# A change to a kernel

A Trainium2 kernel in raw Bass. Each change is traced through the code before it is run; then its result is given, and at the end why.

## The inputs

From the reference program:

~~~python
D_MODEL = 1024
BATCH = 1
SEQ = 512
DEPTH = 2
PLE_DIM = 256
HEAD_DIM = 64
CHUNK = 128
A_HEADS = 4
A_WIDTH = A_HEADS * HEAD_DIM
B_HEADS = 6
B_WIDTH = B_HEADS * HEAD_DIM
RET_THETA = 10000.0
C_HEADS = 6
C_KV_HEADS = 2
C_GROUP = C_HEADS // C_KV_HEADS
C_WIDTH = C_HEADS * HEAD_DIM
C_KV_WIDTH = C_KV_HEADS * HEAD_DIM
WINDOW = 128
ROPE_THETA = 500000.0
ROPE_DIM = HEAD_DIM // 4
MIX_WIDTH = A_WIDTH + B_WIDTH + C_WIDTH
IN_SIZES = (A_WIDTH, A_WIDTH, B_WIDTH, B_WIDTH, B_WIDTH, B_WIDTH, C_WIDTH, C_KV_WIDTH, C_KV_WIDTH)
IN_WIDTH = 2 * A_WIDTH + 4 * B_WIDTH + C_WIDTH + 2 * C_KV_WIDTH
D_FF = ((8 * D_MODEL + 3 * 256 - 1) // (3 * 256)) * 256
EPS = 1e-6
NEG_INF = -1e30
kernel_name = 'hymba_style_gmlp_retention_swa_hybrid'
_drawn_inputs = setup_inputs
def setup_inputs(seed: int = 0) -> dict:
    key = jax.random.key(seed)
    ks = jax.random.split(key, 19)
    f32 = jnp.float32
    def nrm(k, shape, scale):
        return jax.random.normal(k, shape, f32) * scale
    def gain(k, shape):
        return 1.0 + 0.1 * jax.random.normal(k, shape, f32)
    return {
        'x': nrm(ks[0], (BATCH, SEQ, D_MODEL), 1.0),
        'p': nrm(ks[1], (DEPTH, BATCH, SEQ, PLE_DIM), 1.0),
        'norm_mix_pre': gain(ks[2], (DEPTH, D_MODEL)),
        'w_in': nrm(ks[3], (DEPTH, D_MODEL, IN_WIDTH), D_MODEL ** -0.5),
        'gmlp_ln_w': gain(ks[4], (DEPTH, A_WIDTH)),
        'gmlp_ln_b': nrm(ks[5], (DEPTH, A_WIDTH), 0.02),
        'gmlp_ws': nrm(ks[6], (DEPTH, A_HEADS, CHUNK, CHUNK), CHUNK ** -0.5),
        'gmlp_bs': 1.0 + nrm(ks[7], (DEPTH, A_HEADS, CHUNK), 0.1),
        'ret_gn_w': gain(ks[8], (DEPTH, B_WIDTH)),
        'attn_sinks': nrm(ks[9], (DEPTH, C_HEADS), 0.5),
        'w_out': nrm(ks[10], (DEPTH, MIX_WIDTH, D_MODEL), MIX_WIDTH ** -0.5),
        'norm_mix_post': gain(ks[11], (DEPTH, D_MODEL)),
        'norm_ffn_pre': gain(ks[12], (DEPTH, D_MODEL)),
        'w_ffn_in': nrm(ks[13], (DEPTH, D_MODEL, 2 * D_FF), D_MODEL ** -0.5),
        'w_ffn_out': nrm(ks[14], (DEPTH, D_FF, D_MODEL), D_FF ** -0.5),
        'norm_ffn_post': gain(ks[15], (DEPTH, D_MODEL)),
        'w_ple_gate': nrm(ks[16], (DEPTH, D_MODEL, D_MODEL), D_MODEL ** -0.5),
        'w_ple_proj': nrm(ks[17], (DEPTH, PLE_DIM, D_MODEL), PLE_DIM ** -0.5),
        'ple_norm': gain(ks[18], (DEPTH, D_MODEL)),
    }
def setup_inputs(seed=0):
    import zlib
    import numpy as np
    out = dict(_drawn_inputs(seed))
    spreads = {}
    factors = {'gmlp_ln_b': 6.022, 'attn_sinks': 3.251}
    for name, (base, spread) in spreads.items():
        noise = np.random.default_rng([zlib.crc32(name.encode()), seed]).standard_normal(out[name].shape)
        drawn = base * np.exp(spread * noise) if base else spread * noise
        out[name] = jnp.asarray(drawn.astype(out[name].dtype))
    for name, factor in factors.items():
        out[name] = (out[name] * factor).astype(out[name].dtype)
    return out
~~~

## The kernel

This version passes the check below. Parts that the changes do not touch are left out, as marked.

~~~python
import numpy as np
import concourse.bass as bass
from concourse import mybir
F32 = mybir.dt.float32
F32R = mybir.dt.float32r
BF16 = mybir.dt.bfloat16
I32 = mybir.dt.int32
ALU = mybir.AluOpType
ACT = mybir.ActivationFunctionType
AX = mybir.AxisListType
P = 128
D = 1024
S = 512
TILES = S // P
KD = D // P
HD = 64
A_HEADS = 4
B_HEADS = 6
C_HEADS = 6
BW = B_HEADS * HD
AW = A_HEADS * HD
FF = 2816
FCH = FF // P
PLE = 256
EPS = 1e-6
NEG = -1e30
SLOTS = 3
RAWS = 3
PIECE = 1024
GROUPS = {
# ... lines 31 to 38 left out
GNAMES = list(GROUPS)
def plan_strips():
    strips = []
    for g, (_, width) in GROUPS.items():
        n = 1 if width == 256 else 2
        strips += [("in", g, i) for i in range(n)]
    strips += [("out", None, i) for i in (3, 2, 1, 0)]
    strips += [("ffn", None, j) for j in range(FCH)]
    strips += [("fo", None, i) for i in range(FCH // 2)]
    strips += [("ple", None, 0)]
    strips += [("gate", None, i) for i in range(4)]
    return strips
STRIPS = plan_strips()
NS = len(STRIPS)
SIDX = {s: i for i, s in enumerate(STRIPS)}
def plan_mixers():
    at = {}
    def put(u, *e):
        at.setdefault(u, []).append(e)
# ... lines 58 to 60 left out
        for step, name in ((0, "swa_cur"), (1, "swa_prev"), (4, "swa_PT"), (6, "swa_o"), (9, "swa_yT")):
            put(u + step, name, c)
        u = 34 + 4 * c
        for step, name in ((0, "ret_T"), (2, "ret_sc"), (3, "ret_o")):
# ... lines 65 to 71 left out
def plan_schedule(depth):
# ... lines 73 to 76 left out
    layer = 0
    def add(*e, lay=None):
        ev.append((layer if lay is None else lay, e))
    def mm(strip, m, lay=None):
        add("mm", strip, m, lay=lay)
    def close(strip):
        add("conv", SIDX[strip] + SLOTS)
    def tail(pair, renew, after):
# ... lines 85 to 102 left out
    for layer in range(depth):
# ... lines 104 to 202 left out
ACT_EVAC = ["ckv", "cq", "bv", "a", "bg"]
DVE_EVAC = ["bk", "bq"]
POSTS = ["mix", "ffn", "ple"]
TSTAGES = ["mix", "ffn", "gate"]
# ... lines 207 to 209 left out
    def angles(half, theta):
        inv = (1.0 / (f(theta) ** (np.arange(half, dtype=f) / f(half)))).astype(f)
        a = (pos[:, None] * inv[None, :]).astype(f).reshape(TILES, P, half).transpose(1, 0, 2)
        return np.cos(a).astype(f).reshape(P, -1), np.sin(a).astype(f).reshape(P, -1)
# ... lines 214 to 225 left out
TABLE_COLS = {}
# ... lines 227 to 231 left out
TABLE_W = _at
def build_trunk(nc, depth, x_in, p_t, pre_mix, w_in, ln_w, ln_b, ws_t, bs_t, gn_w, sinks, w_out,
                post_mix, pre_ffn, w_ffn_in, w_ffn_out, post_ffn, w_gate, w_ple, ple_norm,
                table, later, out):
    KB = 1024
    BASE = (nc.sbuf_base + 31) // 32 * 32
    def place(name, shape, dt, kb):
        return nc.alloc_sbuf_tensor_at(name, shape, dt, offset=BASE + int(kb * KB))
# ... lines 240 to 260 left out
    bv = place("bv", [P, TILES, BW], F32, 86)
# ... lines 262 to 294 left out
    def T_(name):
        a, b = TABLE_COLS[name]
        return tab[:, a:b]
    tiny_at = [0]
    def small(n):
        a = tiny_at[0]
        tiny_at[0] += n
        return tiny[:, a:a + n]
# ... lines 303 to 322 left out
    rvt = small(6)
    s_v, s_o, v_shift, v_sum = ([decay[:, m, i, :] for m in range(TILES)] for i in range(4))
    gmu = small(4)
    gvar = small(4)
    gvt = small(4)
    gr = [small(4) for _ in range(2)]
    banks = [nc.alloc_psum_tensor(f"bank{i}", [P, 512], F32) for i in range(8)]
    sems = {}
    def sem(name):
        sems[name] = nc.alloc_semaphore(name)
        return sems[name]
# ... lines 334 to 338 left out
    params_loaded = sem("params_loaded")
    ws_loaded = sem("ws_loaded")
    post_w_loaded = sem("post_w_loaded")
    pre_w_loaded = sem("pre_w_loaded")
    mix_col_loaded = sem("mix_col_loaded")
    ple_w_loaded = sem("ple_w_loaded")
    p_loaded = sem("p_loaded")
    stored = sem("stored")
    hi_ready = sem("hi_ready")
    lo_ready = sem("lo_ready")
    mm_done = sem("mm_done")
    x_T = sem("x_T")
    h_hi_ready = sem("h_hi_ready")
    h_lo_ready = sem("h_lo_ready")
    post_sq = sem("post_sq")
    post_r = sem("post_r")
    x_new = sem("x_new")
    ple_ready = sem("ple_ready")
    pre_sq = sem("pre_sq")
    pre_r = sem("pre_r")
    xn_ready = sem("xn_ready")
    evac_act = sem("evac_act")
    evac_dve = sem("evac_dve")
    ck_roped = sem("ck_roped")
    cq_roped = sem("cq_roped")
    b_roped = sem("b_roped")
    v_summed = sem("v_summed")
    v_shifted = sem("v_shifted")
    state_zero = sem("state_zero")
    swa_T = sem("swa_T")
    swa_cT = sem("swa_cT")
    swa_cur = sem("swa_cur")
    swa_S = sem("swa_S")
    swa_prev = sem("swa_prev")
    swa_m = sem("swa_m")
    swa_exp = sem("swa_exp")
    swa_PT = sem("swa_PT")
    swa_PTm = sem("swa_PTm")
    swa_o = sem("swa_o")
    swa_yr = sem("swa_yr")
    ret_T = sem("ret_T")
    ret_kqT = sem("ret_kqT")
    ret_sc = sem("ret_sc")
    ret_scm = sem("ret_scm")
    ret_o = sem("ret_o")
    ret_kv = sem("ret_kv")
    ret_state = sem("ret_state")
    ret_oread = sem("ret_oread")
    ret_v = sem("ret_v")
    ret_r = sem("ret_r")
    ret_yr = sem("ret_yr")
    y_T = sem("y_T")
    y_hi_ready = sem("y_hi_ready")
    y_lo_ready = sem("y_lo_ready")
    ws_ready = sem("ws_ready")
# ... lines 394 to 409 left out
    order_mm = {(layer, *e[1:]): i for i, (layer, e) in enumerate(
        [entry for entry in schedule if entry[1][0] == "mm"])}
    last_use = {layer * NS + SIDX[strip]: i for (layer, strip, _), i in order_mm.items()}
    order_yT = []
    for layer, e in schedule:
        if e[0] in ("swa_yT", "ret_yT", "gmlp_yT"):
            order_yT += [(layer, e)] * (2 if e[0] == "gmlp_yT" else 1)
    def y_count(layer, e):
        return len(order_yT) - order_yT[::-1].index((layer, e))
    order_T = [(layer, *e[1:]) for layer, e in schedule if e[0] == "T"]
    def t_count(layer, stage, m, half=1):
        return 2 * order_T.index((layer, stage, m)) + half + 1
    order_post = [(layer, *e[1:]) for layer, e in schedule if e[0] == "post"]
    def post_count(layer, stage, m):
        return order_post.index((layer, stage, m)) + 1
    def post_used(n):
        layer, stage, m = order_post[n - 1]
        if stage == "ple":
            return ple_ready, layer * TILES + m + 1
        return x_new, x_count(layer, stage, m)
    def x_count(layer, stage, m):
        return layer * 3 * TILES + TSTAGES.index(stage) * TILES + m + 1
    def pre_count(layer, stage, m):
        return layer * 2 * TILES + (TILES if stage == "ffn" else 0) + m + 1
    def xn_count(layer, m):
        return layer * TILES + m + 1
    def mm_count(layer, strip, m):
        return order_mm[(layer, strip, m)] + 1
    def used_count(g):
        return last_use[g] + 1
    def group_final(gname):
        n = 1 if GROUPS[gname][1] == 256 else 2
        return ("in", gname, n - 1)
    def evac(layer, gname, m):
        if gname in ACT_EVAC:
            return evac_act, layer * 4 * len(ACT_EVAC) + 4 * ACT_EVAC.index(gname) + m + 1
        return evac_dve, layer * 4 * len(DVE_EVAC) + 4 * DVE_EVAC.index(gname) + m + 1
    def pieces(g):
        layer, (kind, name, i) = g // NS, STRIPS[g % NS]
        def view(w, k0, kn, c0, cn):
            return w[layer, k0 * P:(k0 + kn) * P, c0:c0 + cn].rearrange("(k p) c -> p k c", p=P)
        if kind == "in":
            c0, width = GROUPS[name]
            kn = KD // (1 if width == 256 else 2)
            return [view(w_in, i * kn + j * kn // 2, kn // 2, c0, width) for j in range(2)]
        if kind == "ffn":
            return [view(w_ffn_in, 0, KD, j * FF + i * P, P) for j in range(2)]
        w = {"out": w_out, "fo": w_ffn_out, "gate": w_gate, "ple": w_ple}[kind]
        return [view(w, 2 * i + j, 1, 0, D) for j in range(2)]
    def piece_size(g):
        kind, name, _ = STRIPS[g % NS]
        return GROUPS[name][1] * (4 if GROUPS[name][1] == 256 else 2) if kind == "in" else PIECE
    def in_parts(g, j):
        kind, name, i = STRIPS[g % NS]
        n = piece_size(g)
        if kind == "out" and 2 <= 2 * i + j < 5:
            return [(slice(0, n), gn_col[:, 2 * i + j - 2:2 * i + j - 1])]
        if kind != "in":
            return [(slice(0, n), None)]
        width = GROUPS[name][1]
        kn = n // width
        k0 = (i * 2 + j) * kn
        return [(slice(k * width, (k + 1) * width), mix_col[:, k0 + k:k0 + k + 1]) for k in range(kn)]
    def swa_bank(c, g):
        return banks[4 + 2 * (c % 2) + g]
    def ret_y_bank(c):
        return banks[7] if c < TILES - 1 else banks[5]
    with nc.Block() as block:
        @block.sync
        def _(sp):
            def load_x(m):
                sp.dma_start(x[:, m, :], x_in[m * P:(m + 1) * P, :]).then_inc(x_loaded[m], 16)
# ... lines 482 to 484 left out
            for g in range(depth * NS):
                layer, s = divmod(g, NS)
                if s == 3:
                    if layer:
                        sp.wait_ge(mm_done, used_count((layer - 1) * NS + SIDX[("gate", None, 0)]))
                        sp.wait_ge(x_new, x_count(layer - 1, "ffn", 3))
                    sp.dma_start(wsT[:], ws_t[layer]).then_inc(ws_loaded, 16)
# ... lines 492 to 503 left out
                if s == SIDX[("ple", None, 0)]:
                    sp.wait_ge(mm_done, used_count(layer * NS + SIDX[("fo", None, 5)]))
                    sp.dma_start(ple_w[:], ple_norm[layer:layer + 1, :].partition_broadcast(P)).then_inc(ple_w_loaded, 16)
                    if layer + 1 < depth:
# ... lines 508 to 517 left out
                        load_x(1)
                    if q == 2:
                        load_x(2)
                        sp.dma_start(tab[:, P:TABLE_W], table[:, P:TABLE_W]).then_inc(table_loaded, 16)
                        load_x(3)
                        sp.dma_start(later_m[:], later).then_inc(consts_loaded, 16)
            for m in range(TILES):
                sp.wait_ge(x_new, x_count(depth - 1, "gate", m))
                sp.dma_start(out[m * P:(m + 1) * P, :], x[:, m, :]).then_inc(stored, 16)
            sp.wait_ge(stored, 16 * TILES)
        @block.tensor
        def _(pe):
            def mm3(out_ap, a_hi, a_lo, b_hi, b_lo, start, stop):
                pe.matmul(out_ap, a_hi, b_hi, start=start, stop=False, skip_group_check=True)
                pe.matmul(out_ap, a_hi, b_lo, start=False, stop=False, skip_group_check=True)
                return pe.matmul(out_ap, a_lo, b_hi, start=False, stop=stop, skip_group_check=True)
            def ts(m):
                return slice(m * P, (m + 1) * P)
            def mm_in(layer, g, strip, m):
                _, name, i = strip
                width = GROUPS[name][1]
                n = 1 if width == 256 else 2
                kn = KD // n
                if i == 0:
                    gi = GNAMES.index(name)
                    if gi:
                        pe.wait_ge(*evac(layer, GNAMES[gi - 1], m))
                    else:
                        pe.wait_ge(h_lo_ready, t_count(layer, "mix", m))
                hi = w_hi[g % SLOTS][:, 0:kn * width].rearrange("p (k c) -> p k c", k=kn)
                lo = w_lo[g % SLOTS][:, 0:kn * width].rearrange("p (k c) -> p k c", k=kn)
                for k in range(kn):
                    if k % (kn // 2) == 0:
                        pe.wait_ge(lo_ready, 2 * g + 1 + k // (kn // 2))
                    kk = i * kn + k
                    last = mm3(banks[m][:, 0:width], h_hi[:, kk, ts(m)], h_lo[:, kk, ts(m)],
                               hi[:, k, :], lo[:, k, :], kk == 0, kk == KD - 1)
                return last
            def mm_rows(a_hi, a_lo, k0, g, m, first, final):
                for k in range(2):
                    for half in range(2):
                        c = slice(k * D + half * 512, k * D + half * 512 + 512)
                        last = mm3(banks[2 * m + half][:, :], a_hi[:, k0 + k, ts(m)], a_lo[:, k0 + k, ts(m)],
                                   w_hi[g % SLOTS][:, c], w_lo[g % SLOTS][:, c],
                                   first and k == 0, final and k == 1)
                return last
            def mm_ffn(layer, g, strip, m):
                j = strip[2]
                cols = slice(0, S) if m is None else slice(m * S // 2, (m + 1) * S // 2)
                for part in range(2):
                    for k in range(KD):
                        c = slice(part * PIECE + k * P, part * PIECE + (k + 1) * P)
                        last = mm3(banks[2 * (j % 4) + part][:, cols], w_hi[g % SLOTS][:, c],
                                   w_lo[g % SLOTS][:, c], h_hi[:, k, cols], h_lo[:, k, cols],
                                   k == 0, k == KD - 1)
                return last
            def block_of(layer, strip, m):
                g = layer * NS + SIDX[strip]
                kind, _, i = strip
                if kind != "in":
                    pe.wait_ge(lo_ready, 2 * (g + 1))
                if kind == "in":
                    last = mm_in(layer, g, strip, m)
                elif kind == "out":
                    if i == 3:
                        if m < 2:
                            pe.wait_ge(*evac(layer, GNAMES[-1], 2 * m + 1))
                        if m == 2:
                            pe.wait_ge(y_lo_ready, y_count(layer, ("ret_yT", 3)))
# ... lines 587 to 591 left out
                elif kind == "ffn":
                    if m is not None:
                        pe.wait_ge(h_lo_ready, t_count(layer, "ffn", max(2 * m + 1, i)))
                    else:
                        if i >= 4:
                            pe.wait_ge(mid_lo_ready, layer * FCH + i - 3)
                        else:
                            pe.wait_ge(h_lo_ready, t_count(layer, "ffn", 3))
                    last = mm_ffn(layer, g, strip, m)
                elif kind == "fo":
                    if i == 0:
# ... lines 603 to 610 left out
                else:
                    if i == 0:
                        pe.wait_ge(ple_ready, layer * TILES + m + 1)
                    last = mm_rows(h_hi, h_lo, 2 * i, g, m, i == 0, i == 3)
                last.then_inc(mm_done, 1)
            def transposes(layer, stage, m):
                src = x[:, m, :]
# ... lines 618 to 633 left out
            def rows(g):
                return slice(HD * g, HD * (g + 1))
            pe.wait_ge(ident_loaded, 16)
            for layer, e in schedule:
# ... lines 638 to 670 left out
                elif kind == "swa_PT":
                    c = e[1]
                    pe.wait_ge(swa_exp, layer * TILES + c + 1)
                    for hh in range(C_HEADS):
                        last = pe.transpose(swa_bank(c, hh // 3)[:, (hh % 3) * P:(hh % 3 + 1) * P],
                                            prob[c % 2][:, hh, :], T_("ident"))
                    last.then_inc(swa_PT, 1)
                elif kind == "swa_o":
                    c = e[1]
                    pe.wait_ge(swa_PTm, layer * TILES + c + 1)
                    for hh in range(C_HEADS):
                        o = swa_bank(c, 0)[:, hh * HD:(hh + 1) * HD]
                        g = hh // 3
                        last = pe.matmul(o, ptl[c % 2][:, hh, :], cv[:, c, rows(g)], start=True, stop=(c == 0),
                                         skip_group_check=True)
                        if c:
                            last = pe.matmul(o, ptu[c % 2][:, hh, :], cv[:, c - 1, rows(g)], start=False,
                                             stop=True, skip_group_check=True)
                    last.then_inc(swa_o, 1)
# ... lines 690 to 695 left out
                                            T_("ident"))
                    last.then_inc(y_T, 1)
                elif kind == "ret_T":
                    c = e[1]
                    pe.wait_ge(b_roped, layer * 2 * TILES + TILES + c + 1)
                    if c:
                        pe.wait_ge(ret_oread, layer * TILES + c)
                        pe.wait_ge(ret_state, layer * 3 + c)
                    else:
                        pe.wait_ge(y_lo_ready, y_count(layer, ("swa_yT", 2)))
                    for i, src in enumerate((bk, bq)):
                        for j in range(3):
                            last = pe.transpose(banks[4 + i][:, j * P:(j + 1) * P],
                                                src[:, c, j * P:(j + 1) * P], T_("ident"))
                    last.then_inc(ret_T, 1)
                elif kind == "ret_sc":
                    c = e[1]
                    pe.wait_ge(ret_kqT, layer * TILES + c + 1)
                    for j in range(3):
                        for g in range(2):
                            last = pe.matmul(banks[4 + g][:, j * P:(j + 1) * P], kqT[rows(g), 0, j, :],
                                             kqT[rows(g), 1, j, :], start=True, stop=True,
                                             skip_group_check=True)
                    last.then_inc(ret_sc, 1)
                elif kind == "ret_o":
                    c = e[1]
                    pe.wait_ge(ret_scm, layer * TILES + c + 1)
                    if c == 0:
                        pe.wait_ge(evac_act, evac(layer, "bv", 3)[1])
                    else:
                        pe.wait_ge(ret_state, layer * 3 + c)
                    for j in range(3):
                        if c:
                            pe.matmul(banks[4][:, j * P:(j + 1) * P], kqT[:, 1, j, :], state[:, j, :],
                                      start=True, stop=False, skip_group_check=True)
                        for g in range(2):
                            cols = slice(j * P + g * HD, j * P + (g + 1) * HD)
                            last = pe.matmul(banks[4][:, cols], scm[:, g, j, :], bv[:, c, cols],
                                             start=(c == 0), stop=True, skip_group_check=True)
                    last.then_inc(ret_o, 1)
                    if c < TILES - 1:
                        for j in range(3):
                            last = pe.matmul(banks[5][:, j * P:(j + 1) * P], bk[:, c, j * P:(j + 1) * P],
                                             bv[:, c, j * P:(j + 1) * P], start=True, stop=True,
                                             skip_group_check=True)
                        last.then_inc(ret_kv, 1)
                elif kind == "ret_yT":
                    c = e[1]
                    pe.wait_ge(ret_yr, layer * TILES + c + 1)
                    if c == 0:
                        pe.wait_ge(y_lo_ready, y_count(layer, ("swa_yT", 3)))
                    elif c < TILES - 1:
                        pe.wait_ge(y_lo_ready, y_count(layer, ("ret_yT", c - 1)))
                    for k in range(3):
                        last = pe.transpose(ret_y_bank(c)[:, k * P:(k + 1) * P], ret_y[:, c, k * P:(k + 1) * P],
                                            T_("ident"))
                    last.then_inc(y_T, 1)
                elif kind == "gmlp_mix":
                    pe.wait_ge(gm_vn, layer * TILES + TILES)
                    pe.wait_ge(ws_ready, layer + 1)
                    pe.wait_ge(y_lo_ready, y_count(layer, ("ret_yT", 2)))
                    for hh in range(A_HEADS):
                        col = (hh % 2) * TILES * HD
                        last = pe.matmul(banks[6 + hh // 2][:, col:col + TILES * HD], wsT[:, hh, :],
                                         vn[:, :, hh * HD:(hh + 1) * HD], start=True, stop=True,
                                         skip_group_check=True)
                    last.then_inc(gm_mix, 1)
# ... lines 763 to 770 left out
        def _(act):
            def y_split(layer, e, bank, dst):
                n = y_count(layer, e)
                act.wait_ge(y_T, n)
                act.activation(dst, bank, ACT.Copy).then_inc(y_hi_ready, 1)
            def conv(g):
                if g >= depth * NS:
                    return
                n = piece_size(g)
                if g >= SLOTS:
                    act.wait_ge(mm_done, used_count(g - SLOTS))
                for j in range(2):
                    q = 2 * g + j
# ... lines 784 to 788 left out
                    for cols, col in in_parts(g, j):
                        last = act.activation(w_hi[g % SLOTS][:, j * n + cols.start:j * n + cols.stop],
                                              raw[q % RAWS][:, cols], ACT.Copy,
                                              scale=1.0 if col is None else col)
                    last.then_inc(hi_ready, 1)
            squares = [0, 0]
            def after_squares():
                if squares[0]:
                    act.wait_ge(pre_sq, squares[0])
                if squares[1]:
                    act.wait_ge(post_sq, squares[1])
# ... lines 800 to 813 left out
            def split_T(layer, stage, m):
                for half in range(2):
                    dst = h_hi[:, 4 * half:4 * half + 4, m * P:(m + 1) * P]
                    act.wait_ge(x_T, t_count(layer, stage, m, half))
                    src = banks[2 * m + half][:, :].rearrange("p (k t) -> p k t", k=4)
                    act.activation(dst, src, ACT.Copy).then_inc(h_hi_ready, 1)
            for layer, e in schedule:
                kind = e[0]
# ... lines 822 to 825 left out
                elif kind == "post":
                    _, stage, m = e
                    n = post_count(layer, stage, m)
                    strip = {"mix": ("out", None, 0), "ffn": ("fo", None, FCH // 2 - 1),
                             "ple": ("ple", None, 0)}[stage]
                    act.wait_ge(mm_done, mm_count(layer, strip, m))
                    if n > 2:
                        act.wait_ge(post_r, n - 2)
# ... lines 834 to 839 left out
                    if stage == "ffn" and m == 0:
                        act.wait_ge(p_loaded, 16 * (layer + 1))
                        act.activation(p_hi[:], p_raw[:], ACT.Copy).then_inc(p_hi_ready, 1)
                elif kind == "pre":
                    pre(layer, e[1], e[2])
                elif kind == "gated":
                    m = e[1]
                    act.wait_ge(mm_done, mm_count(layer, ("gate", None, 3), m))
                    if m or layer:
                        act.wait_ge(x_new, x_count(layer, "gate", m) - 1)
                    act.activation(sig[:, 0:512], banks[2 * m][:, :], ACT.Sigmoid)
                    act.activation(sig[:, 512:D], banks[2 * m + 1][:, :], ACT.Sigmoid).then_inc(sig_ready, 1)
                elif kind == "mid":
                    j = e[1]
                    act.wait_ge(mm_done, mm_count(layer, ("ffn", None, j), 1 if j < 3 else None))
                    if j or layer:
                        act.wait_ge(prod_ready, layer * FCH + j)
# ... lines 857 to 860 left out
                    act.activation(mid_hi[:, j, :], banks[2 * (j % 4) + 1][:, :],
                                   ACT.Copy).then_inc(mid_hi_ready, 1)
                elif kind == "swa_T":
                    c = e[1]
                    act.wait_ge(swa_T, layer * TILES + c + 1)
                    act.activation(cT[:, :, c * P:(c + 1) * P],
                                   banks[4][:, :].rearrange("p (k t) -> p k t", k=4),
                                   ACT.Copy).then_inc(swa_cT, 1)
                elif kind == "swa_cur":
                    c = e[1]
# ... lines 871 to 873 left out
                    for g in range(2):
                        last = act.activation(prob[c % 2][:, 3 * g:3 * g + 3, :],
                                              swa_bank(c, g)[:, 0:BW].rearrange("p (h t) -> p h t", h=3),
                                              ACT.Copy)
                    last.then_inc(swa_S, 1)
                elif kind == "swa_prev":
                    c = e[1]
                    act.wait_ge(swa_m, layer * TILES + c + 1)
                    for hh in range(C_HEADS):
                        act.activation(prob[c % 2][:, hh, :], prob[c % 2][:, hh, :], ACT.Exp, scale=HD ** -0.5,
                                       bias=negm[c % 2][:, hh:hh + 1],
                                       accum_out=lsum[c % 2][:, hh:hh + 1])
                    act.activation(esink[c % 2], dsink[c % 2], ACT.Exp).then_inc(swa_exp, 1)
                elif kind == "swa_yT":
# ... lines 888 to 890 left out
                elif kind == "ret_T":
                    c = e[1]
                    act.wait_ge(ret_T, layer * TILES + c + 1)
                    for i in range(2):
                        last = act.activation(kqT[:, i, :, :],
                                              banks[4 + i][:, 0:BW].rearrange("p (k t) -> p k t", k=3),
                                              ACT.Copy)
                    last.then_inc(ret_kqT, 1)
                elif kind == "ret_o":
                    c = e[1]
                    act.wait_ge(ret_o, layer * TILES + c + 1)
                    act.activation(ret_oc[:, c, :], banks[4][:, 0:BW], ACT.Copy)
                    if c or layer:
                        act.wait_ge(ret_v, layer * TILES + c)
                    act.activation(ret_sq[:], banks[4][:, 0:BW], ACT.Square).then_inc(ret_oread, 1)
                elif kind == "ret_yT":
                    c = e[1]
                    y_split(layer, e, ret_y_bank(c)[:, 0:BW].rearrange("p (k t) -> p k t", k=3),
                            y_hi[:, 2:5, c * P:(c + 1) * P])
                elif kind == "gmlp_yT":
                    n = y_count(layer, e)
                    for k in range(2):
                        act.wait_ge(y_T, n - 1 + k)
                        act.activation(y_hi[:, k, :], banks[6 + k][:, :], ACT.Copy).then_inc(y_hi_ready, 1)
                elif kind == "mm" and e[1][0] == "in":
                    _, strip, m = e
                    name = strip[1]
                    if strip != group_final(name) or name not in ACT_EVAC:
                        continue
                    act.wait_ge(mm_done, mm_count(layer, strip, m))
                    if name == "ckv":
                        act.wait_ge(pre_r, pre_count(layer, "mix", m))
                        act.activation(ck[:, m, :], banks[m][:, 0:P], ACT.Copy, scale=r_mix[m])
                        act.activation(cv[:, m, :], banks[m][:, P:2 * P], ACT.Copy, scale=r_mix[m]).then_inc(evac_act, 1)
                    elif name == "cq":
                        if m >= 2:
                            act.wait_ge(swa_T, layer * TILES + m - 1)
                        act.activation(cq[m % 2][:].rearrange("p (j g d) -> p g j d", j=3, g=2),
                                       banks[m][:, 0:BW].rearrange("p (g j d) -> p g j d", j=3, g=2),
                                       ACT.Copy, scale=r_mix[m]).then_inc(evac_act, 1)
                    elif name == "bv":
                        act.wait_ge(v_shifted, layer * TILES + m + 1)
                        for hh in range(B_HEADS):
                            c = slice(hh * HD, (hh + 1) * HD)
                            last = act.activation(bv[:, m, c], banks[m][:, c], ACT.Identity,
                                                  bias=v_shift[m][:, hh:hh + 1], scale=s_v[m][:, hh:hh + 1])
                        last.then_inc(evac_act, 1)
                    elif name == "bg":
                        act.activation(bg[:, m, :], banks[m][:, 0:BW], ACT.Silu, scale=r_mix[m]).then_inc(evac_act, 1)
                    else:
                        if m == 0:
                            act.wait_ge(swa_prev, (layer + 1) * 3)
                        act.activation(uv[:, m, :], banks[m][:, :], ACT.Gelu_apprx_tanh,
                                       scale=r_mix[m]).then_inc(evac_act, 1)
        @block.gpsimd
        def _(pool):
            steps = [0]
            def step(ins):
                steps[0] += 1
                ins.then_inc(pool_step, 1)
                pool.wait_ge(pool_step, steps[0])
            pool.memset(half_neg, -0.5).then_inc(pool_init, 1)
            pool.memset(neg_big, NEG).then_inc(pool_init, 1)
            pool.wait_ge(pool_init, 2)
            def pre(layer, stage, m):
                n = pre_count(layer, stage, m)
                pool.wait_ge(pre_sq, n)
                if stage == "ffn" and xn_count(layer, m) > 2:
                    pool.wait_ge(xn_ready, xn_count(layer, m) - 2)
                if n > 1:
                    pool.wait_ge(pre_r, n - 1)
                step(pool.tensor_scalar(t_pre, ss_pre[n % 2], EPS, None, ALU.add))
                last = pool.tensor_tensor(r_mix[m] if stage == "mix" else r_pre[n % 2], t_pre, half_neg[:, 0:1],
                                          ALU.pow)
                last.then_inc(pre_r, 1)
                if stage == "mix":
                    h = slice(m * B_HEADS, (m + 1) * B_HEADS)
                    pool.wait_ge(pre_r, n)
                    if n == 1:
                        pool.wait_ge(table_loaded, 16)
                    pool.tensor_scalar(s_v[m], T_("ks")[:, h], r_mix[m], r_mix[m], ALU.mult, ALU.mult)
                    step(pool.tensor_scalar(s_o[m], T_("qs")[:, h], r_mix[m], None, ALU.mult))
            for layer, e in schedule:
                kind = e[0]
                if kind == "post":
                    n = post_count(layer, e[1], e[2])
                    pool.wait_ge(post_sq, 2 * n)
                    if n > 2:
                        pool.wait_ge(*post_used(n - 2))
                    if n > 1:
                        pool.wait_ge(post_r, n - 1)
                    step(pool.tensor_scalar(t_post, ss_post[n % 2][:, 0:1], ss_post[n % 2][:, 1:2], EPS,
                                            ALU.add, ALU.add))
                    pool.tensor_tensor(r_post[n % 2], t_post, half_neg[:, 0:1], ALU.pow).then_inc(post_r, 1)
                elif kind == "pre":
                    pre(layer, e[1], e[2])
                elif kind == "swa_cur" and e[1] == 0:
                    if layer:
                        pool.wait_ge(x_new, x_count(layer - 1, "ffn", 3))
                    pool.memset(state[:], 0.0).then_inc(state_zero, 1)
                    pool.wait_ge(ws_loaded, 16 * (layer + 1))
                    pool.affine_select(out=wsT[:], in_=wsT[:], compare_op=ALU.is_ge, fill=0.0, base=0,
                                       pattern=[[0, A_HEADS], [1, P]],
                                       channel_multiplier=-1).then_inc(ws_ready, 1)
                elif kind == "mm" and e[1] == group_final("bv"):
                    m = e[2]
                    pool.wait_ge(v_summed, layer * TILES + m + 1)
                    step(pool.tensor_scalar(v_shift[m], v_sum[m], -1.0 / HD, None, ALU.mult))
                    pool.tensor_tensor(v_shift[m], v_shift[m], s_v[m], ALU.mult).then_inc(v_shifted, 1)
                elif kind == "ret_o":
                    c = e[1]
                    n = layer * TILES + c + 1
                    oc = ret_oc[:, c, :].rearrange("p (h d) -> p h d", h=6)
                    pool.wait_ge(ret_v, n)
                    if n > 1:
                        pool.wait_ge(ret_r, n - 1)
                    step(pool.tensor_tensor(rvt, rvar[c], s_o[c], ALU.mult))
                    step(pool.tensor_tensor(rvt, rvt, s_o[c], ALU.mult))
                    step(pool.tensor_scalar(rvt, rvt, 1.0 / HD, EPS, ALU.mult, ALU.add))
                    step(pool.tensor_tensor(rr, rvt, half_neg, ALU.pow))
                    step(pool.tensor_tensor(rr, rr, s_o[c], ALU.mult))
                    pool.tensor_tensor(oc, oc, rr[:, :, None].to_broadcast([P, 6, HD]), ALU.mult).then_inc(ret_r, 1)
                elif kind == "gmlp_v":
                    n = layer * TILES + e[1] + 1
                    pool.wait_ge(gm_v, n)
                    if n > 2:
                        pool.wait_ge(gm_vn, n - 2)
                    if n > 1:
                        pool.wait_ge(gm_r, n - 1)
                    step(pool.tensor_scalar(gvt, gvar, 1.0 / HD, EPS, ALU.mult, ALU.add))
                    pool.tensor_tensor(gr[e[1] % 2], gvt, half_neg[:, 0:A_HEADS], ALU.pow).then_inc(gm_r, 1)
        @block.vector
        def _(dve):
            counts = {}
            def done(ins, signal):
                counts[signal.name] = counts.get(signal.name, 0) + 1
                ins.then_inc(signal, 1)
                return signal, counts[signal.name]
            def landed(token):
                if token:
                    dve.wait_ge(*token)
            def step(ins):
                landed(done(ins, dve_step))
            def heads(ap, n):
                return ap.rearrange("p (h d) -> p h d", h=n)
            def conv(g):
# ... lines 1037 to 1039 left out
                for j in range(2):
# ... lines 1041 to 1044 left out
                    for cols, col in in_parts(g, j):
                        if col is None:
                            last = dve.tensor_tensor(lo, raw[q % RAWS][:, cols], hi, ALU.subtract)
                        else:
                            last = dve.scalar_tensor_tensor(out=lo[:, cols], in0=raw[q % RAWS][:, cols],
                                                            scalar=col, in1=hi[:, cols],
                                                            op0=ALU.mult, op1=ALU.subtract)
                    done(last, lo_ready)
            def pre(layer, m):
                n = pre_count(layer, "ffn", m)
                dve.wait_ge(pre_r, n)
                if xn_count(layer, m) > 2:
                    lay, r = divmod(xn_count(layer, m) - 3, TILES)
                    dve.wait_ge(x_T, t_count(lay, "ffn", r))
                dve.wait_ge(pre_w_loaded, 16 * (layer + 1))
                done(dve.scalar_tensor_tensor(out=xn[(xn_count(layer, m) - 1) % 2][:], in0=x[:, m, :],
                                              scalar=r_pre[n % 2], in1=pre_w[:], op0=ALU.mult, op1=ALU.mult), xn_ready)
            def rope_full(layer, which, m):
                dst = (bk, bq)[which]
                xr = banks[m][:, 0:BW].rearrange("p (h s d) -> p h s d", h=6, s=2)
                ar = rope_a[:].rearrange("p (h s d) -> p h s d", h=6, s=2)
                br = rope_b[:].rearrange("p (h s d) -> p h s d", h=6, s=2)
                cos = T_("rcos")[:, m * 32:(m + 1) * 32][:, None, None, :].to_broadcast([P, 6, 2, 32])
                sin = T_("rsin")[:, m * 32:(m + 1) * 32][:, None, None, :].to_broadcast([P, 6, 2, 32])
                landed(spent.get("rope"))
                dve.tensor_tensor(ar, xr, cos, ALU.mult)
                landed(done(dve.tensor_tensor(br, xr, sin, ALU.mult), evac_dve))
                o = dst[:, m, :].rearrange("p (h s d) -> p h s d", h=6, s=2)
                dve.tensor_tensor(o[:, :, 0, :], ar[:, :, 0, :], br[:, :, 1, :], ALU.subtract)
                spent["rope"] = done(dve.tensor_tensor(o[:, :, 1, :], ar[:, :, 1, :], br[:, :, 0, :], ALU.add), b_roped)
            def rope_part(buf, n, m, signal):
                xr = heads(buf, n)[:, :, 0:16].rearrange("p h (s d) -> p h s d", s=2)
                ar = rope_a[:, 0:16 * n].rearrange("p (h s d) -> p h s d", h=n, s=2)
                br = rope_b[:, 0:16 * n].rearrange("p (h s d) -> p h s d", h=n, s=2)
                landed(spent.get("rope"))
                cos = T_("scos")[:, m * 8:(m + 1) * 8][:, None, None, :].to_broadcast([P, n, 2, 8])
                sin = T_("ssin")[:, m * 8:(m + 1) * 8][:, None, None, :].to_broadcast([P, n, 2, 8])
                dve.tensor_tensor(ar, xr, cos, ALU.mult)
                step(dve.tensor_tensor(br, xr, sin, ALU.mult))
                dve.tensor_tensor(xr[:, :, 0, :], ar[:, :, 0, :], br[:, :, 1, :], ALU.subtract)
                spent["rope"] = done(dve.tensor_tensor(xr[:, :, 1, :], ar[:, :, 1, :], br[:, :, 0, :], ALU.add), signal)
            def y_split(layer, e, bank, hi, lo):
                dve.wait_ge(y_hi_ready, y_count(layer, e))
                done(dve.tensor_tensor(lo, bank, hi.bitcast(F32), ALU.subtract), y_lo_ready)
            def mask3(ap):
                return ap[:, None, :].to_broadcast([P, 3, P])
            dve.wait_ge(pool_init, 2)
            spent = {}
            def split_T(layer, stage, m):
                for half in range(2):
                    src = banks[2 * m + half][:, :].rearrange("p (k t) -> p k t", k=4)
                    hi = h_hi[:, 4 * half:4 * half + 4, m * P:(m + 1) * P]
                    lo = h_lo[:, 4 * half:4 * half + 4, m * P:(m + 1) * P]
                    dve.wait_ge(h_hi_ready, t_count(layer, stage, m, half))
                    done(dve.tensor_tensor(lo, src, hi.bitcast(F32), ALU.subtract), h_lo_ready)
            for layer, e in schedule:
# ... lines 1101 to 1200 left out
                elif kind == "ret_o":
                    c = e[1]
                    if c < TILES - 1:
# ... lines 1204 to 1206 left out
                        landed(spent.get("state"))
                        for r in (slice(0, HD), slice(HD, P)):
                            st = state[r, :, r]
                            kv = banks[5][:, 0:BW].rearrange("p (j e) -> p j e", j=3)[r, :, r]
                            last = dve.tensor_tensor(st, st, kv, ALU.add)
                        spent["state"] = done(last, ret_state)
                    dve.wait_ge(ret_oread, layer * TILES + c + 1)
                    done(dve.tensor_reduce(rvar[c], heads(ret_sq[:], 6), AX.X, ALU.add), ret_v)
                elif kind == "ret_norm":
                    c = e[1]
                    dve.wait_ge(evac_act, evac(layer, "bg", c)[1])
                    dve.wait_ge(ret_r, layer * TILES + c + 1)
                    done(dve.tensor_tensor(ret_y[:, c, :], ret_oc[:, c, :], bg[:, c, :], ALU.mult), ret_yr)
                elif kind == "ret_yT":
                    c = e[1]
                    y_split(layer, e, ret_y_bank(c)[:, 0:BW].rearrange("p (k t) -> p k t", k=3),
                            y_hi[:, 2:5, c * P:(c + 1) * P], y_lo[:, 2:5, c * P:(c + 1) * P])
                elif kind == "gmlp_v":
                    m = e[1]
                    dve.wait_ge(evac_act, evac(layer, "a", m)[1])
                    v = heads(uv[:, m, AW:2 * AW], A_HEADS)
                    step(dve.tensor_reduce(gmu, v, AX.X, ALU.add))
                    step(dve.tensor_scalar(gmu, gmu, 1.0 / HD, None, ALU.mult))
                    step(dve.tensor_tensor(heads(vn[:, m, :], A_HEADS), v,
                                           gmu[:, :, None].to_broadcast([P, A_HEADS, HD]), ALU.subtract))
                    step(dve.tensor_tensor(vsq[:], vn[:, m, :], vn[:, m, :], ALU.mult))
                    if m or layer:
                        dve.wait_ge(gm_r, layer * TILES + m)
                    done(dve.tensor_reduce(gvar, heads(vsq[:], A_HEADS), AX.X, ALU.add), gm_v)
                elif kind == "gmlp_n":
                    m = e[1]
                    dve.wait_ge(gm_r, layer * TILES + m + 1)
                    vch = heads(vn[:, m, :], A_HEADS)
                    step(dve.tensor_tensor(vch, vch, gr[m % 2][:, :, None].to_broadcast([P, A_HEADS, HD]),
                                           ALU.mult))
                    step(dve.tensor_tensor(vn[:, m, :], vn[:, m, :], lnw[:], ALU.mult))
                    done(dve.tensor_tensor(vn[:, m, :], vn[:, m, :], lnb[:], ALU.add), gm_vn)
                elif kind == "gmlp_mix":
                    dve.wait_ge(gm_mix, layer + 1)
                    for b in range(2):
                        mixed = banks[6 + b][:, :].rearrange("p (h c d) -> p h c d", h=2, c=TILES)
                        bias = bs[:, 2 * b:2 * b + 2, None, None].to_broadcast([P, 2, TILES, HD])
                        both = vn[:, :, 2 * b * HD:(2 * b + 2) * HD].rearrange("p c (h d) -> p h c d", h=2)
                        biased = done(dve.tensor_tensor(both, mixed, bias, ALU.add), dve_step)
                    landed(biased)
                    u = uv[:, :, 0:AW]
                    done(dve.tensor_tensor(u, u, vn[:], ALU.mult), gm_ya)
                elif kind == "gmlp_yT":
                    n = y_count(layer, e)
                    for k in range(2):
                        dve.wait_ge(y_hi_ready, n - 1 + k)
                        done(dve.tensor_tensor(y_lo[:, k, :], banks[6 + k][:, :], y_hi[:, k, :].bitcast(F32),
                                          ALU.subtract), y_lo_ready)
                elif kind == "mm" and e[1][0] == "in":
                    _, strip, m = e
                    name = strip[1]
                    if strip != group_final(name):
                        continue
                    if name == "ckv":
                        dve.wait_ge(table_loaded, 16)
                        dve.wait_ge(evac_act, evac(layer, name, m)[1])
                        rope_part(ck[:, m, :], 2, m, ck_roped)
                    elif name == "cq":
                        dve.wait_ge(evac_act, evac(layer, name, m)[1])
                        rope_part(cq[m % 2][:], 6, m, cq_roped)
                    elif name == "bv":
                        dve.wait_ge(mm_done, mm_count(layer, strip, m))
                        done(dve.tensor_reduce(v_sum[m], heads(banks[m][:, 0:BW], 6), AX.X, ALU.add), v_summed)
                    elif name in DVE_EVAC:
                        dve.wait_ge(mm_done, mm_count(layer, strip, m))
                        rope_full(layer, DVE_EVAC.index(name), m)
_ORDER = ["x_in", "p_t", "pre_mix", "w_in", "ln_w", "ln_b", "ws_t", "bs_t", "gn_w", "sinks", "w_out",
          "post_mix", "pre_ffn", "w_ffn_in", "w_ffn_out", "post_ffn", "w_gate", "w_ple", "ple_norm",
          "table", "later"]
def kernel(x, p, norm_mix_pre, w_in, gmlp_ln_w, gmlp_ln_b, gmlp_ws, gmlp_bs, ret_gn_w, attn_sinks,
           w_out, norm_mix_post, norm_ffn_pre, w_ffn_in, w_ffn_out, norm_ffn_post, w_ple_gate,
           w_ple_proj, ple_norm):
    import concourse.bacc as bacc
    from concourse.bass_utils import run_bass_kernel_spmd
    depth = w_in.shape[0]
    table, later = small_tables()
    values = {
        "x_in": np.asarray(x)[0],
        "p_t": np.asarray(p)[:, 0].transpose(0, 2, 1),
        "pre_mix": np.asarray(norm_mix_pre).reshape(depth, KD, P).transpose(0, 2, 1), "pre_ffn": norm_ffn_pre,
        "w_in": w_in, "ln_w": gmlp_ln_w, "ln_b": gmlp_ln_b,
        "ws_t": np.asarray(gmlp_ws).transpose(0, 3, 1, 2),
        "bs_t": np.asarray(gmlp_bs).transpose(0, 2, 1),
        "gn_w": np.asarray(ret_gn_w).reshape(depth, 3, P).transpose(0, 2, 1), "sinks": attn_sinks, "w_out": w_out, "post_mix": norm_mix_post,
        "w_ffn_in": w_ffn_in, "w_ffn_out": w_ffn_out, "post_ffn": norm_ffn_post,
        "w_gate": w_ple_gate, "w_ple": w_ple_proj, "ple_norm": ple_norm,
        "table": table, "later": later,
    }
    nc = bacc.Bacc("TRN2", target_bir_lowering=False, num_devices=1)
    arrays, args = {}, []
    for name in _ORDER:
        a = np.ascontiguousarray(values[name])
        arrays[f"in_{name}"] = a
        args.append(nc.dram_tensor(f"in_{name}", a.shape, mybir.dt.from_np(a.dtype), kind="ExternalInput").ap())
    out = nc.dram_tensor("out", [S, D], F32, kind="ExternalOutput").ap()
# ... lines 1307 to 1310 left out
~~~

## The check

Each version is built for the chip and then run in the instruction-level simulator with its race detector on. The run must end, and the outputs must be finite and agree with the reference within bounds. A version can fail by a data race, a semaphore race, a deadlock, NaN or inf, wrong values, a read of memory that it has not written, or a refusal by the build. The simulator fills memory that was never written with NaN and refuses most reads of bytes that still belong to an earlier tile. The race detector takes semaphore waits and drains, with what follows from them, as order. Queue order serves between TensorE's matmuls and transposes, except in the row-tile case below; on another engine it does not order a compute instruction's write after an earlier compute instruction's read, whatever the distance. It also counts as data races, when nothing orders them, two engines on one PSUM bank and 32-partition quadrant, reads included; two matmuls from different row tiles of one tiling mode into one bank and quadrant; and two Pool instructions in which different Q7 cores both read or both write the same 16 partitions, the cores being counted from each operand's start partition. A wait on an engine's compute instruction covers its earlier compute instructions. Most reads of SBUF or PSUM bytes last written under another tensor's name are refused, padding included.

## Change 1, to the kernel above

~~~diff
--- before.py
+++ after.py
@@ -363,7 +363,7 @@
     cq_roped = sem("cq_roped")
     b_roped = sem("b_roped")
     v_summed = sem("v_summed")
-    v_shifted = sem("v_shifted")
+    v_ready = sem("v_ready")
     state_zero = sem("state_zero")
     swa_T = sem("swa_T")
     swa_cT = sem("swa_cT")
@@ -542,6 +542,8 @@
                     gi = GNAMES.index(name)
                     if gi:
                         pe.wait_ge(*evac(layer, GNAMES[gi - 1], m))
+                        if GNAMES[gi - 1] == "bv":
+                            pe.wait_ge(v_summed, layer * TILES + m + 1)
                     else:
                         pe.wait_ge(h_lo_ready, t_count(layer, "mix", m))
                 hi = w_hi[g % SLOTS][:, 0:kn * width].rearrange("p (k c) -> p k c", k=kn)
@@ -720,9 +722,8 @@
                 elif kind == "ret_o":
                     c = e[1]
                     pe.wait_ge(ret_scm, layer * TILES + c + 1)
-                    if c == 0:
-                        pe.wait_ge(evac_act, evac(layer, "bv", 3)[1])
-                    else:
+                    pe.wait_ge(v_ready, layer * TILES + c + 1)
+                    if c:
                         pe.wait_ge(ret_state, layer * 3 + c)
                     for j in range(3):
                         if c:
@@ -929,12 +930,7 @@
                                        banks[m][:, 0:BW].rearrange("p (g j d) -> p g j d", j=3, g=2),
                                        ACT.Copy, scale=r_mix[m]).then_inc(evac_act, 1)
                     elif name == "bv":
-                        act.wait_ge(v_shifted, layer * TILES + m + 1)
-                        for hh in range(B_HEADS):
-                            c = slice(hh * HD, (hh + 1) * HD)
-                            last = act.activation(bv[:, m, c], banks[m][:, c], ACT.Identity,
-                                                  bias=v_shift[m][:, hh:hh + 1], scale=s_v[m][:, hh:hh + 1])
-                        last.then_inc(evac_act, 1)
+                        act.activation(bv[:, m, :], banks[m][:, 0:BW], ACT.Copy).then_inc(evac_act, 1)
                     elif name == "bg":
                         act.activation(bg[:, m, :], banks[m][:, 0:BW], ACT.Silu, scale=r_mix[m]).then_inc(evac_act, 1)
                     else:
@@ -995,8 +991,11 @@
                 elif kind == "mm" and e[1] == group_final("bv"):
                     m = e[2]
                     pool.wait_ge(v_summed, layer * TILES + m + 1)
+                    v = bv[:, m, :].rearrange("p (h d) -> p h d", h=6)
                     step(pool.tensor_scalar(v_shift[m], v_sum[m], -1.0 / HD, None, ALU.mult))
-                    pool.tensor_tensor(v_shift[m], v_shift[m], s_v[m], ALU.mult).then_inc(v_shifted, 1)
+                    pool.wait_ge(evac_act, evac(layer, "bv", m)[1])
+                    step(pool.tensor_tensor(v, v, v_shift[m][:, :, None].to_broadcast([P, 6, HD]), ALU.add))
+                    pool.tensor_tensor(v, v, s_v[m][:, :, None].to_broadcast([P, 6, HD]), ALU.mult).then_inc(v_ready, 1)
                 elif kind == "ret_o":
                     c = e[1]
                     n = layer * TILES + c + 1
~~~

### Trace

1. The hunks, in order.
 - Hunk 1: the semaphore `v_shifted` is replaced by `v_ready`.
 - Hunk 2, PE `mm_in`: for the group that follows "bv", a second wait, `v_summed` at `layer * TILES + m + 1`, before `banks[m]` is rewritten.
 - Hunk 3, PE `ret_o`: the `evac_act` wait at c == 0 becomes a `v_ready` wait for every c. The `ret_state` wait for c > 0 stays.
 - Hunk 4, ACT "bv": the `v_shifted` wait and six Identity activations (bias `v_shift[m]`, scale `s_v[m]`) become one Copy of `banks[m][:, 0:BW]` into `bv[:, m, :]`, still raising `evac_act`.
 - Hunk 5, Pool at the last "bv" strip: `v_shift[m]` keeps only its first operation. A wait on `evac_act` and two in-place operations on `bv[:, m, :]` follow, the last raising `v_ready`.

2. Hunk 1, the name. The printed uses of `v_shifted` were the ACT wait and the Pool increment, and both lines go. `v_ready` is raised once per (layer, m) by Pool and waited on only by PE. One semaphore replaces another, so the count does not grow.

3. Hunk 5, operands and arithmetic. `bv` is placed as `[P, TILES, BW]` in F32, so `bv[:, m, :]` is [128, 384] and its view is [128, 6, 64]. `v_shift[m]` and `s_v[m]` are used as six columns per partition and broadcast to [128, 6, 64]. All of these are SBUF, and the Trainium skill's PSUM page bars GpSimd only from PSUM.
 The old value was `s_v * v + (-sum/64) * s_v`. The new one is `(v + (-sum/64)) * s_v`. These agree apart from rounding, and `s_v` is still multiplied in once. Values hold.

4. Hunk 5, order inside Pool. Does the add read a finished `v_shift[m]`? `step` increments `pool_step` and waits for it, so the tensor_scalar has ended. The add is also a `step`, so the multiply follows a completed add. `s_v[m]` was written in `pre`, where the `step` on `s_o[m]` waits on a later Pool instruction; the stated check has a wait cover an engine's earlier instructions. All these operands start on the same partitions, so each Q7 core meets its own 16 partitions.
 The bytes of `bv[:, m, :]` come from the ACT Copy, and `pool.wait_ge(evac_act, evac(layer, "bv", m)[1])` covers it. In layer 0 "bv" has index 2 in `ACT_EVAC`, so m = 0 waits for 9 and m = 3 for 12; in layer 1 the base is 20, giving 29 and 32. Each count is the one raised by that Copy, given the formula that other waits use. In-place Pool access is closed.

5. Hunk 3, readers of `bv`. For c = 0 in layer 0 PE waits for `v_ready` >= 1, for c = 2 for 3, for c = 3 for 4; in layer 1, c = 3 waits for 8. `ret_o` reads `bv[:, c, cols]` and `ret_kv` reads `bv[:, c, ...]`, both chunk c only. The finished multiply is ahead of each.
 Does dropping the wait on `evac_act` leave anything unread? Pool had waited for the chunk's `evac_act` before raising `v_ready`, so ACT's write is covered through Pool.

6. Deadlock question. Pool at "bv" m needs DVE's `v_summed` and ACT's `evac_act`; ACT and DVE each need `mm_done` for that strip. Neither now waits for Pool there. PE needs Pool only at `ret_o`, which previously needed all four evacuations of "bv". `plan_schedule` and `plan_mixers` are partly left out, so the exact positions are unseen, but no printed wait forms a cycle.

7. Hunk 2, rewriting the bank. PE now waits for both the ACT reader (`evac`) and the DVE reader (`v_summed`) of `banks[m]` before the next group starts with its first matmul. For m = 0 of layer 0 that is `evac_act` >= 9 and `v_summed` >= 1. This replaces the order that ACT's former wait gave through Pool. The table of `GROUPS` is left out, so which group follows is not visible; the test on `GNAMES[gi - 1]` selects it where there is one.

8. Hunk 4, the removed wait. The old line `act.wait_ge(v_shifted, layer * TILES + m + 1)` carried an order: DVE reduces `banks[m]`, raises `v_summed`; Pool waits for it, raises `v_shifted`; ACT then reads `banks[m]`. What orders the two reads now?
 ACT at the last "bv" strip: `act.wait_ge(mm_done, mm_count(layer, strip, m))`, then the Copy from `banks[m][:, 0:BW]`.
 DVE at the same event: `dve.wait_ge(mm_done, mm_count(layer, strip, m))`, then `dve.tensor_reduce(v_sum[m], heads(banks[m][:, 0:BW], 6), ...)`.
 Both wait for the same number and both are released by the same matmul. The access is bank m, partitions 0 to 127, columns 0 to 383, on both engines: all four quadrants coincide.

9. Could another chain separate the two? For ACT after DVE, ACT would have to wait for a signal that DVE raises at or after this reduce. The signal is `v_summed`, and its waiters are Pool (hunk 5) and PE (hunk 2); neither feeds ACT before the Copy, since PE's wait guards the following group. For DVE after ACT, DVE would have to wait for a signal that ACT raises at or after this Copy, such as `evac_act` of this chunk, or for a result of it. The DVE branch for "bv" has only the `mm_done` wait; the `evac_act` waits in the "ckv" and "cq" branches concern other groups.
 Trips: m = 0 puts both on bank 0, m = 1 on bank 1, m = 3 on bank 3, each released by its own `mm_done`. Layer 1 repeats it. Parts of both engines' `conv` are left out, yet the printed ACT wait in it is on `mm_done` of an earlier strip, and nothing printed there concerns this reduce.
 Two reads do not make this harmless. The Trainium skill's PSUM page says that ScalarE and VectorE on one bank and quadrant at once raise a collision, read against read included, with colliding readers mostly getting wrong data. The check counts the unordered pair as a data race whether or not the cycles meet.

10. Remaining places, briefly. Layer 1's Copy overwrites `bv[:, m, :]` after `mm_done` of layer 1's "bv" matmuls, which PE issues after layer 0's `ret_o` reads, and the PSUM page has matmuls complete in program order. PE's `ret_o` had waited for `v_ready`, so Pool's accesses to `bv`, `v_shift` and `s_v` are ahead as well. No fault here.

11. Weighing. The arithmetic, the counts, the readers of `bv` and the bank's reuse all hold. The fault is the pair in steps 8 and 9: the ACT Copy and the DVE tensor_reduce on `banks[m]`, eight times over two layers, with no order since the wait on `v_shifted` went. It does not depend on a slow or fast schedule. The forecast is a data race, a PSUM bank conflict, first at "bv" m = 0 in layer 0.

Verdict before the run: it fails with a data race (chance of passing: 4 in 100).

### Result

The version failed with a data race.

~~~text
PsumBankConflict: PSUM bank conflict (core 0): DVE READ(bank0) and the earlier Activation READ(bank0) both use PSUM bank 0, partitions 0-31, and nothing orders them: the earlier instruction is Activation instruction #115 and engine DVE is only synchronized with Activation instructions through #114.
Prior Instruction I-8008 : ACT Activation wait:S[mm_done]>=33 out=[dt.float32@bv_76_set:[[1536, 128], [1, 384]]] in=[dt.float32@bank0_set:[[512, 128], [1, 384]], 0, 1, 0] func=ActivationFunctionType.Copy  update:S[evac_act]++1
Current Instruction I-10057 : DVE TensorReduce wait:S[mm_done]>=33 out=[dt.float32@decay_68_set+18:[[96, 128], [1, 6]]] in=[dt.float32@bank0_set:[[512, 128], [64, 6], [1, 64]]] op=AluOpType.add axis=AxisListType.X  update:S[v_summed]++1
  F
~~~

## Trying a fix

Steps 8 and 9 found this: the ACT Copy (I-8008) and DVE TensorReduce (I-10057) both read bank0 after only `mm_done` >= 33. ACT must wait for this chunk's `v_summed`, which restores DVE before ACT without the Pool link. No other printed place shows it.

~~~diff
--- before.py
+++ after.py
@@ -931,4 +931,5 @@
                                        ACT.Copy, scale=r_mix[m]).then_inc(evac_act, 1)
                     elif name == "bv":
+                        act.wait_ge(v_summed, layer * TILES + m + 1)
                         act.activation(bv[:, m, :], banks[m][:, 0:BW], ACT.Copy).then_inc(evac_act, 1)
                     elif name == "bg":
~~~

DVE raises `v_summed` to 1 for m = 0 and 8 for the last chunk of layer 1, so each Copy follows its own reduce. The reduce needs only `mm_done`, and the passing version already had ACT behind it through Pool, so no new cycle forms. What remains is a second fault that the first hid, such as the in-place Pool work on `bv` or a semaphore race on `v_ready`; the trace found neither. A pass is likely. Chance of passing: 90 in 100.

The patched version passed the check.

The pass confirms that the missing order between the two reads was the fault, and that nothing behind it stops this check; the patched version was not run on a chip. The patch cures it. ACT no longer waits for Pool, so the change keeps its aim, but the Copy now follows the reduce. PE's added `v_summed` wait is redundant in the patched version. A DVE wait on the chunk's `evac_act` before the reduce would order the pair too; that version was not run.

## Why change 1 failed

The rule that decides is in the check and in the Trainium skill's PSUM page: two engines on one bank and 32-partition quadrant conflict when nothing orders them, reads included. Before the change, the chain from DVE's `v_summed` through Pool's `v_shifted` to ACT protected these lines.

A chip is exposed too: that page reports ScalarE and VectorE reads colliding, with mostly wrong data and status 1004, when the accesses overlap.

The trace in hindsight. Steps 8 and 9 decided the case, and they hold. The text of the message shows partitions 0-31, the first of the four quadrants named in step 8. The counts recompute: `evac_act` 9 and 12 in layer 0, 29 and 32 in layer 1; `v_ready` 1, 3, 4 and 8; eight pairs over two layers.

Step 6 is too wide where it says that PE needs Pool only at `ret_o`: PE also waits for Pool's `ws_ready` at `gmlp_mix`. The change leaves that wait alone.

Steps 6, 7, 9 and 10 leaned in part on left-out lines (`plan_schedule`, `GROUPS`, `conv`). The pass of the patched version shows that Pool's in-place operations on `bv` and the `v_ready` waits of steps 3 to 5 pass the check, with no deadlock. The message reports only the first pair; it says nothing of m = 1 to 3 or of layer 1.

To carry over. When a change deletes a wait before a PSUM access, check whether that wait, directly or through another engine, was what kept a second engine's read or write of the same bank and quadrant apart.
